# A change to a kernel

A Trainium2 kernel in raw Bass. Each change is traced through the code before it is run; then its result is given, and at the end why.

## The inputs

From the reference program:

~~~python
D_MODEL = 1024
BATCH = 1
SEQ = 1024
DEPTH = 1
HEAD_DIM = 64
Q_BLOCK = 128
EPS = 1e-6
A_HEADS = 8
A_W = A_HEADS * HEAD_DIM
B_HEADS = 8
B_W = B_HEADS * HEAD_DIM
B_Q_RANK = 256
B_KV_RANK = 128
IDX_HEADS = 8
IDX_DIM = 32
IDX_TOPK_MAX = 256
C_GROUPS = ((128, 1), (512, 4), (2048, 16))
C_HEADS_PER_GROUP = 4
C_HEADS = C_HEADS_PER_GROUP * len(C_GROUPS)
C_W = C_HEADS * HEAD_DIM
IN_WIDTHS = (A_W, A_W, A_W, A_HEADS, A_W,
             B_Q_RANK, B_KV_RANK, IDX_DIM, IDX_HEADS, B_W,
             C_W, C_W, C_W, C_W,
             D_MODEL, D_MODEL, D_MODEL)
D_IN = sum(IN_WIDTHS)
kernel_name = "hybrid_fox_dsa_dilated_gated"
F32 = jnp.float32
_drawn_inputs = setup_inputs
def setup_inputs(seed: int = 0) -> dict:
    key = jax.random.key(seed)
    ks = jax.random.split(key, 16)
    nrm = lambda k, shape, fan_in: jax.random.normal(k, shape, F32) * (fan_in ** -0.5)
    return {
        "x": jax.random.normal(ks[0], (BATCH, SEQ, D_MODEL), F32),
        "norm_g": 1.0 + 0.05 * jax.random.normal(ks[1], (DEPTH, D_MODEL), F32),
        "w_in": nrm(ks[2], (DEPTH, D_MODEL, D_IN), D_MODEL),
        "b_forget": 1.0 + 0.5 * jax.random.normal(ks[3], (DEPTH, A_HEADS), F32),
        "g_cq": 1.0 + 0.05 * jax.random.normal(ks[4], (DEPTH, B_Q_RANK), F32),
        "w_uq": nrm(ks[5], (DEPTH, B_Q_RANK, B_W), B_Q_RANK),
        "w_uq_idx": nrm(ks[6], (DEPTH, B_Q_RANK, IDX_HEADS * IDX_DIM), B_Q_RANK),
        "g_ckv": 1.0 + 0.05 * jax.random.normal(ks[7], (DEPTH, B_KV_RANK), F32),
        "w_ukv": nrm(ks[8], (DEPTH, B_KV_RANK, 2 * HEAD_DIM), B_KV_RANK),
        "w_a": nrm(ks[9], (DEPTH, A_W, D_MODEL), A_W),
        "w_b": nrm(ks[10], (DEPTH, B_W, D_MODEL), B_W),
        "w_c": nrm(ks[11], (DEPTH, C_W, D_MODEL), C_W),
        "w_o": nrm(ks[12], (DEPTH, D_MODEL, D_MODEL), D_MODEL),
        "final_g": 1.0 + 0.05 * jax.random.normal(ks[13], (D_MODEL,), F32),
    }
def setup_inputs(seed=0):
    import zlib
    import numpy as np
    out = dict(_drawn_inputs(seed))
    spreads = {}
    factors = {'g_ckv': 6.884}
    for name, (base, spread) in spreads.items():
        noise = np.random.default_rng([zlib.crc32(name.encode()), seed]).standard_normal(out[name].shape)
        drawn = base * np.exp(spread * noise) if base else spread * noise
        out[name] = __import__('jax').numpy.asarray(drawn.astype(out[name].dtype))
    for name, factor in factors.items():
        out[name] = (out[name] * factor).astype(out[name].dtype)
    return out
~~~

## The kernel

This version passes the check below. Parts that the changes do not touch are left out, as marked.

~~~python
from contextlib import ExitStack
import numpy as np
import concourse.bass as bass
from concourse import mybir
P = 128
D = 1024
T = 1024
KC = D // P
TB = T // P
HALF = 512
HD = 64
A_HEADS, B_HEADS, C_HEADS, IDX_HEADS = 8, 8, 12, 8
# ... lines 13 to 23 left out
COL, at = {}, 0
# ... lines 25 to 30 left out
ACTF = mybir.ActivationFunctionType
# ... lines 32 to 34 left out
RATE_B = 0.84
# ... lines 36 to 38 left out
SHARES = 3
PW = 432
NCH = {"a": 4, "b": 4, "c": 6}
def c_slope(h):
    return float(np.float32(2.0 ** (-8.0 * (h + 1) / C_HEADS)))
def build_plan():
    plan, uses, blocks = [], [0] * 4, []
    count = {"ring": 0, "tp": 0, "hs": 0, "S": 0, "L": 0, "unit": 0, "z": 0, "zt": 0, "qk": 0}
    tiles, unit_of_tp, units_seen, last_split = {}, [], [], {}
# ... lines 48 to 50 left out
    def ring():
        count["ring"] += 1
        return use(2 + count["ring"] % 2)
    def nxt(name, n=1):
        count[name] += n
        return count[name] - n
    def step(kind, **kw):
        plan.append((kind, kw))
        return kw
# ... lines 60 to 77 left out
    def tile_pieces(kind, c, src, chunks=KC, parts=1, **kw):
        u = [use(0), use(1)]
        tiles[kind, c] = u
# ... lines 81 to 95 left out
        for base in range(0, chunks, 4):
            nk = min(4, chunks - base)
            last = base + nk == chunks
# ... lines 99 to 116 left out
    def pump(pieces):
        waiting = len(soon)
        owed[0] += pieces
        while owed[0] >= 1 and fill:
            owed[0] -= 1
            flush_later()
            try:
                next(fill[0])
            except StopIteration:
                fill.pop(0)
                owed[0] += 1
                continue
            while waiting and soon:
                waiting -= 1
                soon.pop(0)()
        while waiting and soon:
            waiting -= 1
            soon.pop(0)()
        if not fill:
            owed[0] = 0.0
    def flush():
        while fill:
            pump(1)
        flush_later()
        flush_soon()
    picking = [("bit", n) for n in range(32)] + [("bound", 0), ("above", 0), ("above", 1), ("count", 0), ("equal", 0), ("equal", 1)]
    picking += [(kind, i) for i in range(2, TB) for kind in ("ties", "mask")]
    def pick():
# ... lines 145 to 191 stand in the diff
            if x["br"] == "b" and s == 0:
                next(fill[0])
                owed[0] = 0.5
# ... lines 195 to 209 stand in the diff
                    flush()
                    fill.extend(qkv(br, ch + 1) if ch + 1 < NCH[br] else after())
            def v_turns(ch=ch):
# ... lines 213 to 228 stand in the diff
        for half in range(2):
            step("share_turn", br=br, half=half, use=ring())
    def merge(br):
        n = NCH[br]
        early = EARLY if br == "a" else 0
        for c in range(early, n):
            for piece, _ in enumerate(tile_pieces("z" + br, c, "h", br=br)):
# ... lines 236 to 255 left out
    def turn_back(half, parts, free=None):
# ... lines 257 to 294 left out
    for parts in ((0, 1), (2, 3)):
# ... lines 296 to 357 left out
    assert not picking
    step("phase", name="a")
    attend("a", lambda: [tile_pieces("ea", c, "h") for c in range(EARLY)] + [merge("a")])
    step("phase", name="b")
# ... lines 362 to 368 stand in the diff
    fill.append(merge("b"))
    flush()
    step("phase", name="o")
    first_wo = len(blocks)
    for half in range(2):
        for cc in range(KC):
            blocks.append(dict(kind="wo", nk=4, c=cc, half=half))
# ... lines 376 to 387 left out
    plan = ordered
    return plan, blocks, dict(unit_of_tp=unit_of_tp, units=units_seen, tiles=tiles, first_wo=first_wo)
def hybrid_layer_kernel(nc, x, norm_g, w_in, b_forget, g_cq, w_uq, w_uq_idx, g_ckv, w_ukv, w_a, w_b, w_c, w_o, final_g,
                        out):
    plan, blocks, info = build_plan()
    tiles, units = info["tiles"], info["units"]
    with ExitStack() as ctx:
        def sb(name, shape, dt=F32, es=ctx):
# ... lines 396 to 401 left out
        def at(kib, name, shape, dt=F32):
            with ExitStack() as es:
                if kib:
                    sb(name + "_below", [P, int(kib * 256)], F32, es)
                return sb(name, shape, dt, es)
# ... lines 407 to 422 left out
        Y = {"c": at(0, "yc", [P, 6, T]), "a": at(0, "ya", [P, 4, T]), "b": at(64, "yb", [P, 4, T])}
# ... lines 424 to 426 left out
        def by_turns(tiles, channels):
            return [tiles[ch % len(tiles)] for ch in range(channels)]
        k_c = [hi_lo(k, f"kc{k}") for k in (16, 88, 80)]
        Q = {"c": by_turns([hi_lo(k, f"qc{k}") for k in (24, 36)], NCH["c"]),
             "a": by_turns([hi_lo(k, f"qa{k}") for k in (80, 16)], NCH["a"])}
        K = {"c": [k_c[0], k_c[1], k_c[0], k_c[1], k_c[2],
                   (at(64, "kc_high", [P, T], F32R)[:], at(72, "kc_low", [P, T], F32R)[:])],
             "a": by_turns([hi_lo(k, f"ka{k}") for k in (88, 56)], NCH["a"])}
# ... lines 435 to 441 stand in the diff
        bits, cand, keep, pos, val, thr, over, above, carry, need = (state[:, i, :] for i in range(10))
        pos, val, thr, over, need = (t.bitcast(F32) for t in (pos, val, thr, over, need))
        bmc = at(62, "bmc", [P, 2, 2 * P])
        negc = [at(k, f"negc{k}", [P, T]) for k in (64, 48, 52)]
        khb, qb, srow = at(80, "khb", [P, 2, T], F32R), at(88, "qb", [P, 2, 2, HALF], F32R), at(76, "srow", [P, T])
        statT, natS = at(24, "statT", [8, 3, T]), at(36, "natS", [P, TB, 3, 2, 4])
# ... lines 448 to 464 left out
        share_b = sb("share_b", [P, SHARES, HALF])
        ident = sb("ident", [P, P])
        tri_b = sb("tri_b", [P, P], BF16)
# ... lines 468 to 474 left out
        den = wnat
        top8 = sb("top8", [P, 8])
        nmax = sb("nmax", [P, 8])
        ssq = sb("ssq", [P, TB])
# ... lines 479 to 484 stand in the diff
        banks8 = [slot[0][:, 0:HALF], slot[0][:, HALF:T], slot[1][:, 0:HALF], slot[1][:, HALF:T],
                  bank[2][:], bank[3][:], bank[0][:], bank[1][:]]
        qb_dram = nc.dram_tensor("qb_scratch", [B_HEADS // 2, P, T], F32, kind="Internal").ap()
        kb_dram = nc.dram_tensor("kb_scratch", [P, 2, T], F32R, kind="Internal").ap()
        vb_dram = nc.dram_tensor("vb_scratch", [P, TB, HD], F32, kind="Internal").ap()
        share_dram = {br: nc.dram_tensor(f"share_scratch_{br}", [C_HEADS, T], F32, kind="Internal").ap() for br in "cab"}
        cum_dram = nc.dram_tensor("cum_scratch", [A_HEADS, T], F32, kind="Internal").ap()
# ... lines 492 to 498 left out
        bank_full = [sem(f"bank_full{i}") for i in range(4)]
        bank_free = [sem(f"bank_free{i}") for i in range(4)]
        slot_full, slot_free, logit_ready = sem("slot_full"), sem("slot_free"), sem("logit_ready")
# ... lines 502 to 511 left out
        cum_stored, negc_in = sem("cum_stored"), [sem(f"negc_in{i}") for i in range(4)]
# ... lines 513 to 518 left out
        bias_ready = sem("bias_ready")
# ... lines 520 to 529 left out
        def full(eng, u):
            eng.wait_ge(bank_full[u[0]], u[1] + 1)
        def freed(eng, u):
            eng.wait_ge(bank_free[u[0]], u[1] + 1)
        def claim(pe, u):
            if u[1]:
                pe.wait_ge(bank_free[u[0]], u[1])
# ... lines 537 to 545 left out
        def block_done(eng, n):
            if blocks[n]["last"]:
                full(eng, blocks[n]["done"])
            else:
                eng.wait_ge(w_used, sum(not b["last"] for b in blocks[:n + 1]))
        loads, arrived = [], [0] * RAW
        for n, b in enumerate(blocks):
            rows = slice(b.get("base", 0) * P, (b.get("base", 0) + b["nk"]) * P)
            kind, c = b["kind"], b["c"]
            def cols(w, col, width=P):
# ... lines 556 to 584 left out
        def logit_bias(u, hh):
            if u["br"] == "a":
                return negc[(2 * u["ch"] + hh) % 4][:, 0:u["W"]]
            if u["br"] == "b":
                return score_of(u["b"])
            return bmc[:, hh, 0:P] if u["ch"] // 2 == 2 else bmc[:, hh, 2 * P - u["W"]:2 * P]
        def stats_of(u, hh):
# ... lines 592 to 603 stand in the diff
        for kind, a in plan:
            steps.setdefault(kind, []).append(a)
        last_low = {"w" + br: max(z["hs"] for z in steps["z_split"] if z["br"] == br) + 1 for br in "cab"}
        mix_base = {"a": 0, "b": 2 * KC}
        b_low = max(r["hs"] for r in steps["back"] if r["part"] < 3) + 1
        last_S, last_pv, last_logit = {}, {}, {}
# ... lines 610 to 616 stand in the diff
        stat_uses = [a["use"] for a in steps["stat_turn"]]
        def turned_room(eng, grp):
            if grp["tp"] >= PTS:
                full(eng, info["unit_of_tp"][grp["tp"] - PTS]["pv"])
# ... lines 621 to 634 left out
        def _(sp):
# ... lines 636 to 641 left out
            for j in range(4):
                for at_col, name, width in ((0, "cq", 384), (384, "kidx", 40), (424, "fa", 8)):
                    w = w_in[0, 2 * j * P:(2 * j + 2) * P, COL[name]:COL[name] + width].rearrange("(k p) c -> p k c", p=P)
                    sp.dma_start(pw_raw[:, 2 * j:2 * j + 2, at_col:at_col + width], w).then_inc(nat_in[j], 16)
# ... lines 646 to 666 left out
        def _(pool):
            g = nc.gpsimd
            chain = [0]
            def then(ins):
                chain[0] += 1
                ins.then_inc(pool_consts, 1)
                pool.wait_ge(pool_consts, chain[0])
# ... lines 674 to 701 left out
            for kind, a in plan:
                if kind == "phase":
# ... lines 704 to 714 left out
                    if a["name"] == "c":
                        bias = b_forget[0].rearrange("(o h) -> o h", o=1).to_broadcast([P, A_HEADS])
# ... lines 717 to 813 left out
        def _(pe):
# ... lines 815 to 819 left out
            for kind, a in plan:
# ... lines 821 to 878 left out
                elif kind == "gate_sums":
                    pe.wait_ge(gates_ready, 1)
                    for half, u in enumerate(a["u"]):
# ... lines 882 to 884 left out
                        ins.then_inc(bank_full[u[0]], 1)
                elif kind == "b_k":
                    pe.wait_ge(pw_low, 3)
                    for th, u in enumerate(a["u"]):
                        claim(pe, u)
                        ts = slice(th * HALF, (th + 1) * HALF)
                        split_product(bank[u[0]][:], ukv_hl[:, 0, 0:2, :], ukv_hl[:, 1, 0:2, :], ckv_hl[:, 0, ts],
                                      ckv_hl[:, 1, ts], True, True).then_inc(bank_full[u[0]], 1)
                elif kind == "b_v":
# ... lines 894 to 899 left out
                    ins.then_inc(bank_full[u[0]], 1)
                elif kind in ("b_q", "i_q"):
# ... lines 902 to 906 left out
                    ts, cols = slice(th * HALF, (th + 1) * HALF), slice(a["c"] * P, (a["c"] + 1) * P)
# ... lines 908 to 910 left out
                    ins.then_inc(bank_full[u[0]], 1)
                elif kind == "i_dots":
# ... lines 913 to 915 left out
                    if a["S"] >= 2:
                        pe.wait_ge(slot_free, a["S"] - 1)
# ... lines 918 to 920 left out
                    for i in a["rows"]:
                        W = (i + 1) * P
                        for c0 in range(0, W, HALF):
                            c1 = min(W, c0 + HALF)
# ... lines 925 to 927 left out
                    ins.then_inc(slot_full, 1)
                elif kind == "v_turn":
# ... lines 930 to 936 left out
                    ins.then_inc(bank_full[a["use"][0]], 1)
                elif kind == "logits":
                    br, W = a["br"], a["W"]
                    if br != "b" and a["b"] == 0:
                        for w in "qk":
                            for u in tiles[w + br, a["ch"]]:
# ... lines 943 to 947 left out
                        pe.wait_ge(slot_free, last_slot(a) - 1)
                    if br == "b":
                        tq = slice(a["b"] % 4 * P, (a["b"] % 4 + 1) * P)
                        qt, kt, first = (qb[:, a["b"] // 4, 0, :], qb[:, a["b"] // 4, 1, :]), (khb[:, 0, :], khb[:, 1, :]), 0
# ... lines 952 to 981 stand in the diff
                        first = a["b"] // 2 * 2
# ... lines 983 to 994 stand in the diff
                        pe.wait_ge(slot_free, units_c[-1]["S"] + 1)
                    for j in range(4):
                        b = 4 * a["half"] + j
                        ins = pe.transpose(bank[a["use"][0]][0:8, j * P:(j + 1) * P],
                                           stat[:, a["g"], b].rearrange("p a h -> p (a h)"), ident[:])
                    ins.then_inc(bank_full[a["use"][0]], 1)
                elif kind == "stat_back":
# ... lines 1002 to 1008 left out
                    ins.then_inc(bank_full[a["use"][0]], 1)
                elif kind == "share_turn":
# ... lines 1011 to 1018 left out
                    ins.then_inc(bank_full[a["use"][0]], 1)
                elif kind == "final":
                    pe.wait_ge(slot_free, a["S"])
                    for half in range(2):
# ... lines 1023 to 1026 left out
                        for cc, tb in order:
# ... lines 1028 to 1030 left out
                            if half == 0 and cc == 0 and tb >= 4:
                                b = (2, 3, 0, 1)[tb - 4]
                                pe.wait_ge(bank_free[b], a["uses"][b])
# ... lines 1034 to 1044 left out
        def _(act):
# ... lines 1046 to 1048 left out
            def then(ins):
                chain[0] += 1
                ins.then_inc(act_chain, 1)
                act.wait_ge(act_chain, chain[0])
# ... lines 1053 to 1071 left out
            for kind, a in plan:
# ... lines 1073 to 1079 left out
                elif kind == "x_norm":
# ... lines 1081 to 1083 left out
                    first, last = a["blocks"]
# ... lines 1085 to 1137 left out
                elif kind == "gate_sums":
                    for half, u in enumerate(a["u"]):
                        full(act, u)
                        A(f_cum[:, half * HALF:(half + 1) * HALF], bank[u[0]][0:A_HEADS, :], ACTF.Copy,
                          scale=-1.0).then_inc(bank_free[u[0]], 1)
# ... lines 1143 to 1146 left out
                elif kind == "b_v":
                    u = a["u"][0]
                    full(act, u)
                    A(v_st[:].rearrange("p b d -> p (b d)"), bank[u[0]][:], ACTF.Copy).then_inc(bank_free[u[0]], 1)
                elif kind == "q_split":
                    ch, half = a["ch"], a["half"]
                    act.wait_ge(qb_in[half], 16 * (ch + 1))
                    A(qb[:, half, 0, :], qb[:, half, 1, :].bitcast(F32), ACTF.Copy).then_inc(q_high, 1)
                elif kind in ("b_q", "i_q"):
                    c, th, u = a["c"], a["th"], a["u"]
                    if kind == "b_q":
# ... lines 1158 to 1161 left out
                        dst, scale, done_sem = bq_raw[:], qs[:, c:c + 1], bank_free[u[0]]
                    else:
                        if c:
                            act.wait_ge(kv_spilled, 32)
                        dst, scale, done_sem = iq_hl[c][:, 0, :], 1.0, high_ready
                    full(act, u)
                    A(dst[:, th * HALF:(th + 1) * HALF], bank[u[0]][:], ACTF.Copy, scale=scale).then_inc(done_sem, 1)
                elif kind == "i_dots":
                    act.wait_ge(slot_full, a["S"] + 1)
                    if a["n"] >= RELUS:
                        act.wait_ge(relu_used, a["n"] - RELUS + 1)
                    W = sum((i + 1) * P for i in a["rows"])
                    A(relu_t[:, a["n"] % RELUS, 0:W], slot[a["S"] % 2][:, 0:W], ACTF.Relu).then_inc(slot_free, 1)
                elif kind in ("qc", "qa", "kc", "ka", "vc", "va"):
                    br, what, th = kind[1], kind[0], a["th"]
                    if what == "v" and a["c"] and th == 0:
                        full(act, tiles["V" + br, a["c"] - 1, 1])
                    elif kind == "vc" and th == 0:
                        act.wait_ge(kv_spilled, 32)
                    elif what != "v" and a["c"] >= 2 and th == 0:
                        act.wait_ge(slot_full, last_S[br, a["c"] - 2] + 1)
                    elif br == "a" and a["c"] == 0 and th == 0:
                        act.wait_ge(slot_full, last_S["c", NCH["c"] - (1 if what == "v" else 2)] + 1)
# ... lines 1185 to 1193 left out
                    if what == "v":
                        ins.then_inc(bank_free[th], 1)
                    else:
                        ins.then_inc(qk_high, 1)
                elif kind == "v_turn":
# ... lines 1199 to 1202 left out
                    A(V[br][a["ch"] % 2][:, 4 * a["half"]:4 * a["half"] + 4, :].rearrange("p b c -> p (b c)"), bank[a["use"][0]][:],
                      ACTF.Copy).then_inc(bank_free[a["use"][0]], 1)
                elif kind == "logits":
                    if a["br"] == "c" and a["b"] == 0:
                        g = a["ch"] // 2
                        if a["ch"]:
                            act.wait_ge(logit_ready, last_logit["c", a["ch"] - 1] + 1)
                        else:
                            act.wait_ge(pool_consts, 12)
                        m = band if g < 2 else pairs
                        for hh in range(2):
                            A(bmc[:, hh, 0:m.shape[1]], m, ACTF.Copy,
# ... lines 1215 to 1226 stand in the diff
                    u = a["unit"]
                    for grp in u["groups"][a["groups"]]:
                        b = grp["use"][0]
                        n = len(grp["parts"])
                        full(act, grp["use"])
                        turned_room(act, grp)
                        A(PT[u["br"]][:, grp["tp"] % PTS, 0:n, :].rearrange("p c q -> p (c q)"), bank[b][:, 0:n * P],
                          ACTF.Copy).then_inc(bank_free[b], 1)
# ... lines 1235 to 1241 stand in the diff
                    elif br == "c" and ch // 2 == 1:
# ... lines 1243 to 1249 stand in the diff
                        W = P * (j + 3)
                        A(idle_out[:, 0:W], score_of(j + 2), ACTF.Sign, bias=cand[:, j:j + 1].bitcast(F32), scale=-1.0,
                          accum_out=val[:, j:j + 1]).then_inc(act_counted, 1)
                        counted += 1
                        act.wait_ge(act_counted, counted)
                elif kind == "stat_turn":
                    if a["half"] == 0:
                        full(act, a["use"])
                        y, src = stat_rows(a)
                        A(y, src, ACTF.Copy).then_inc(bank_free[a["use"][0]], 1)
                elif kind == "stat_back":
                    full(act, a["use"])
                    A(natS[:].rearrange("p i g a h -> p (i g a h)"), bank[a["use"][0]][:, 0:TB * 24],
                      ACTF.Copy).then_inc(bank_free[a["use"][0]], 1)
                    act.wait_ge(share_diff, 1)
                    A(eS[:], eS[:], ACTF.Exp).then_inc(share_exp, 1)
                elif kind == "share_turn":
                    full(act, a["use"])
                    n = C_HEADS if a["br"] == "c" else A_HEADS
                    A(share_rows[a["br"]][0:n, a["half"] * HALF:(a["half"] + 1) * HALF], bank[a["use"][0]][0:n, :],
                      ACTF.Copy).then_inc(share_rows_full, 1)
                    act.wait_ge(share_rows_full, 2 * "cab".index(a["br"]) + a["half"] + 1)
                    act.sem_inc(bank_free[a["use"][0]], 1)
                elif kind == "z":
                    br, c, th = a["br"], a["c"], a["th"]
                    full(act, a["u"][th])
                    if a["held"] is not None:
                        act.wait_ge(low_ready, a["held"] + 1)
                    A(tm[:, 2 * th, :], bank[th][:], ACTF.Tanh, scale=0.5).then_inc(z_tanh, 1)
                elif kind == "z_early":
# ... lines 1280 to 1284 left out
                    A(tm_early[:, th, :], bank[th][:], ACTF.Tanh, scale=0.5).then_inc(z_tanh, 1)
                elif kind == "z_split":
                    th = a["th"]
                    act.wait_ge(z_mul, a["zn"] + 1)
                    A(YH[a["br"]][:, a["c"], th * HALF:(th + 1) * HALF], tm[:, 2 * th + 1, :], ACTF.Copy).then_inc(high_ready, 1)
                elif kind == "g":
# ... lines 1291 to 1298 left out
                    A(gate_of(br, c, th), bank[th][:], ACTF.Tanh, scale=0.5).then_inc(bank_free[th], 1)
                elif kind == "m_split":
# ... lines 1301 to 1304 left out
                    A(hs[:, 0, cc, :], mT[:, cc, :], ACTF.Copy, scale=0.25).then_inc(m_high, 1)
                elif kind == "final":
                    for cc in range(KC):
                        if cc >= KC - 2:
                            A(hs[:, 0, cc, :], mT[:, cc, :], ACTF.Copy, scale=0.25).then_inc(m_high, 1)
# ... lines 1310 to 1312 left out
                    for b in range(TB):
                        act.wait_ge(o_free, b + 1)
                        A(junk_o[:, 0:HALF], xo[b][:, 0:HALF], ACTF.Square, accum_out=top8[:, b:b + 1]).then_inc(o_ssq_first, 1)
                        act.wait_ge(res_ready, b + 1)
                        A(junk_o[:, HALF:D], xo[b][:, HALF:D], ACTF.Square, accum_out=ssq[:, b:b + 1]).then_inc(o_ssq, 1)
# ... lines 1318 to 1322 left out
        def _(dve):
# ... lines 1324 to 1326 left out
            def then(ins):
                chain[0] += 1
                ins.then_inc(dve_chain, 1)
                dve.wait_ge(dve_chain, chain[0])
# ... lines 1331 to 1343 left out
            def next_bit(n):
                if n == 0:
                    dve.wait_ge(pool_causal, PICKS)
                    for j in range(PICKS):
                        W = P * (j + 3)
# ... lines 1349 to 1362 left out
            def count(j, op):
                W = P * (j + 3)
# ... lines 1365 to 1373 left out
            for kind, a in plan:
# ... lines 1375 to 1382 left out
                elif kind == "x_norm":
# ... lines 1384 to 1387 left out
                    first, last = a["blocks"]
# ... lines 1389 to 1439 left out
                elif kind == "x_turn":
# ... lines 1441 to 1447 left out
                    ins.then_inc(bank_free[b], 1)
# ... lines 1449 to 1455 left out
                elif kind == "gates":
                    dve.wait_ge(bias_in, 16)
                    v.tensor_tensor(f_sum[:], fnat, f_bias[:, 0:1, :].to_broadcast([P, TB, A_HEADS]), ALU.add).then_inc(
# ... lines 1459 to 1462 left out
                elif kind == "gate_sums":
                    for u in a["u"]:
                        freed(dve, u)
                    v.tensor_tensor_scan(f_cum[:], f_cum[:], f_cum[:], 0.0, ALU.add, ALU.max).then_inc(cum_ready, 1)
                elif kind in ("qc", "kc", "qa", "ka"):
# ... lines 1468 to 1474 left out
                    v.scalar_tensor_tensor(to, src, SCALE if kind[0] == "q" else 1.0, was.bitcast(F32),
                                           ALU.mult, ALU.subtract).then_inc(bank_free[th], 1)
                elif kind == "b_k":
# ... lines 1478 to 1481 left out
                    for th, u in enumerate(a["u"]):
                        dve.wait_ge(low_ready, a["hs"] + th + 1)
                        dve.sem_inc(bank_free[u[0]], 1)
# ... lines 1485 to 1489 left out
                elif kind == "i_q":
# ... lines 1491 to 1495 left out
                    dve.sem_inc(bank_free[u[0]], 1)
                elif kind == "i_dots":
                    dve.wait_ge(slot_free, a["S"] + 1)
# ... lines 1499 to 1501 left out
                    for i in a["rows"]:
                        W, w = (i + 1) * P, wnat[:, i, a["h"]:a["h"] + 1]
# ... lines 1504 to 1506 left out
                        else:
                            ins = v.scalar_tensor_tensor(score_of(i), part, w, score_of(i), ALU.mult, ALU.add)
                        to += W
                    ins.then_inc(relu_used, 1)
                    if a["h"] == IDX_HEADS - 1:
# ... lines 1512 to 1530 stand in the diff
                    for j in range(PICKS):
                        if j not in BY_ACT:
                            then(count(j, ALU.is_lt))
                elif kind == "bound":
                    next_bit(32)
                    then(v.tensor_scalar(above, bits, 0xFFFF, None, ALU.bitwise_and))
                    then(v.tensor_scalar(above, above, 1.0, None, ALU.add))
# ... lines 1538 to 1560 left out
                elif kind == "ties":
                    i, j, W = a["n"], a["n"] - 2, P * (a["n"] + 1)
# ... lines 1563 to 1566 left out
                elif kind == "mask":
                    i, j, W = a["n"], a["n"] - 2, P * (a["n"] + 1)
# ... lines 1569 to 1573 left out
                elif kind == "stat_turn":
                    if a["half"] == 1:
                        full(dve, a["use"])
                        y, src = stat_rows(a)
                        v.tensor_copy(y, src).then_inc(bank_free[a["use"][0]], 1)
                elif kind == "stat_back":
                    freed(dve, a["use"])
                    nm = [natS[:, :, g, 0, :] for g in range(3)]
                    dn = [natS[:, :, g, 1, :] for g in range(3)]
# ... lines 1583 to 1682 left out
def kernel(**inputs):
# ... lines 1684 to 1689 left out
    for name in _INS:
        a = _np.ascontiguousarray(inputs[name])
        arrays[f"in_{name}_dram"] = a
        args.append(nc.dram_tensor(f"in_{name}_dram", a.shape, _mybir.dt.from_np(a.dtype), kind="ExternalInput").ap())
    for i, (shape, dtype) in enumerate(_OUTS):
        dt = _mybir.dt.from_np(_np.dtype(dtype))
        args.append(nc.dram_tensor(f"out_{i}_dram", shape, dt, kind="ExternalOutput").ap())
# ... lines 1697 to 1699 left out
~~~

## The check

Each version is built for the chip and then run in the instruction-level simulator with its race detector on. The run must end, and the outputs must be finite and agree with the reference within bounds. A version can fail by a data race, a semaphore race, a deadlock, NaN or inf, wrong values, a read of memory that it has not written, or a refusal by the build. The simulator fills memory that was never written with NaN and refuses most reads of bytes that still belong to an earlier tile.

## Change 1, to the kernel above

~~~diff
--- before.py
+++ after.py
@@ -145,47 +145,55 @@
         if picking:
             kind, n = picking.pop(0)
             step(kind, n=n)
-    def pair_run(units, before, rate):
-        n = len(units)
+    def pair_run(runs, before, rate):
+        n = len(runs)
         defer[0] = True
         for s in range(n + 2):
             for f in before.get(s, []):
                 f()
             def logits():
-                x = units[s]
-                x["slots"] = 2 if x["W"] > HALF else 1
-                x.update(S=nxt("S", x["slots"]), L=nxt("L", 2), unit=nxt("unit"))
-                units_seen.append(x)
-                plan.append(("logits", x))
-            def turn(x, groups):
-                for g in x["groups"][groups]:
+                run, wide = runs[s], sum(x["W"] for x in runs[s])
+                slots = 2 if wide > HALF else 1
+                first_S, first_L, col = nxt("S", slots), nxt("L", 2 * len(run)), 0
+                for k, x in enumerate(run):
+                    x.update(slots=slots, S=first_S, L=[first_L + k, first_L + len(run) + k], col=col,
+                             last=x is run[-1], run=run, held=runs[s - 1][0] if s else None)
+                    col += x["W"]
+                    units_seen.append(x)
+                    plan.append(("logits", x))
+            def turn(run, groups):
+                for g in run[0]["groups"][groups]:
                     g.update(use=ring(), tp=nxt("tp"))
-                    unit_of_tp.append(x)
-                step("turn", unit=x, groups=groups)
-            between = s < n and s >= 1 and units[s - 1]["W"] > HALF
+                    unit_of_tp.append(run[0])
+                step("turn", unit=run[0], groups=groups)
+            between = 1 <= s < n and runs[s - 1][0]["slots"] == 2
             if s < n and not between:
                 logits()
             if s >= 2:
-                units[s - 2]["pv"] = ring()
-                plan.append(("pv", units[s - 2]))
+                pv = ring()
+                for x in runs[s - 2]:
+                    x["pv"] = pv
+                    plan.append(("pv", x))
             if 1 <= s <= n:
-                x = units[s - 1]
-                parts = [(hh, c) for hh in range(2) for c in range(x["W"] // P)]
-                x["groups"] = [dict(parts=parts[g0:g0 + 4]) for g0 in range(0, len(parts), 4)]
+                parts = [(x["b"], hh, c) for x in runs[s - 1] for hh in range(2) for c in range(x["W"] // P)]
+                groups = [dict(parts=parts[g0:g0 + 4]) for g0 in range(0, len(parts), 4)]
+                for x in runs[s - 1]:
+                    x["groups"] = groups
                 if between:
-                    turn(x, slice(0, 2))
+                    turn(runs[s - 1], slice(0, 2))
                     logits()
-                    turn(x, slice(2, None))
+                    turn(runs[s - 1], slice(2, None))
                 else:
-                    turn(x, slice(0, None))
+                    turn(runs[s - 1], slice(0, None))
             if s < n:
-                plan.append(("exp", units[s]))
-                if units[s]["br"] == "c" and s % 2 == 1:
+                plan.append(("exp", runs[s][-1]))
+                if runs[s][0]["br"] == "c":
                     pick()
-            x = units[min(s, n - 1)]
+            x = runs[min(s, n - 1)][-1]
+            many = len(runs[min(s, n - 1)])
             if s < n and x["br"] == "a" and x["ch"] == NCH["a"] - 1 and x["b"] in (5, 6):
                 step("q_split", ch=0, half=x["b"] - 5)
-            if s < n and x["br"] == "b" and x["ch"] and x["b"] == 2:
+            if s < n and x["br"] == "b" and x["ch"] and x["b"] == 1:
                 step("q_split", ch=x["ch"], half=1)
             if s < n and x["br"] == "b" and x["ch"] + 1 < NCH["b"] and x["b"] == 6:
                 step("q_split", ch=x["ch"] + 1, half=0)
@@ -195,15 +203,15 @@
             elif x["br"] != "b" and s >= n:
                 pump(1 if s == n else 0)
             elif x["br"] == "a" and x["ch"] == NCH["a"] - 1:
-                pump(1 if x["b"] >= 3 else 0)
+                pump(1 + (x["b"] == 3) * 0 if x["b"] >= 3 else 0)
             elif x["br"] == "c" and x["ch"] in (0, NCH["c"] - 1):
-                pump(1.25 if x["ch"] == 0 else 1.375)
+                pump(many * (1.25 if x["ch"] == 0 else 1.375))
             else:
-                pump(2 * rate)
+                pump(many * 2 * rate)
             flush_later()
         defer[0] = False
     def attend(br, after):
-        units, before = [], {}
+        runs, before = [], {}
         for ch in range(NCH[br]):
             def next_fill(ch=ch):
                 if br != "c" or ch:
@@ -213,16 +221,20 @@
                 for half in range(2):
                     tiles["V" + br, ch, half] = ring()
                     step("v_turn", br=br, ch=ch, half=half, use=tiles["V" + br, ch, half])
-            at = len(units)
+            at = len(runs)
             before.setdefault(at, []).append(next_fill)
             before.setdefault(at + 1, []).append(v_turns)
             if br == "a":
                 for h in range(2 * ch, 2 * ch + 2) if ch else ():
-                    before.setdefault(at - 7 + 2 * (h % 2), []).append(lambda h=h: step("gate_row", h=h))
+                    before.setdefault(at - 5 + 2 * (h % 2), []).append(lambda h=h: step("gate_row", h=h))
             for b in range(TB):
                 W = {0: P * min(b + 1, 2), 1: P * (b % 2 + 1), 2: P}[ch // 2] if br == "c" else P * (b + 1)
-                units.append(dict(br=br, ch=ch, b=b, W=W))
-        pair_run(units, before, 0.8)
+                x = dict(br=br, ch=ch, b=b, W=W)
+                if b % 2 and (br == "c" or b < 4):
+                    runs[-1].append(x)
+                else:
+                    runs.append([x])
+        pair_run(runs, before, 0.8)
     def qkv(br, ch, parts=1):
         return [tile_pieces(w + br, ch, "h", parts=parts) for w in "qkv"]
     def share_turns(br):
@@ -362,7 +374,8 @@
     defer[0] = True
     next(fill[0])
     share_turns("a")
-    pair_run([dict(br="b", ch=ch, b=b, W=(b + 1) * P) for ch in range(NCH["b"]) for b in range(TB)], {}, RATE_B)
+    pair_run([[dict(br="b", ch=ch, b=b, W=(b + 1) * P) for b in bs] for ch in range(NCH["b"])
+              for bs in ((0, 1), (2, 3), (4,), (5,), (6,), (7,))], {}, RATE_B)
     share_turns("b")
     flush()
     step("phase", name="b_merge")
@@ -435,7 +448,7 @@
         V = {"c": [at(k, f"vc{k}", [P, TB, P]) for k in (32, 44)], "a": [at(k, f"va{k}", [P, TB, P]) for k in (68, 24)],
              "b": at(96, "vb", [P, TB, HD])}
         VT = {"c": at(48, "vtc", [P, T]), "a": at(72, "vta", [P, T])}
-        PR = {"c": at(52, "pc", [P, 2, 2 * P]), "a": at(28, "pa", [P, 2, T]), "b": at(32, "pb", [P, 2, T])}
+        PR = {"a": at(28, "pa", [P, 2, T]), "b": at(32, "pb", [P, 2, T])}
         PT = {"c": at(54, "ptc", [P, 4, 4, P]), "a": at(36, "pta", [P, 4, 4, P]), "b": at(40, "ptb", [P, 4, 4, P])}
         idle_out, ties = at(96, "idle_out", [P, T], BF16), at(96, "ties", [P, T], F16)
         idle_out8, state = at(71, "idle_out8", [P, 6 * P], U8), at(71.75, "state", [P, 10, PICKS], I32)
@@ -479,6 +492,7 @@
         rstd = sb("rstd", [P, 3, TB])
         qs = sb("qs", [P, B_HEADS // 2])
         negc.insert(1, negc_rows)
+        PR["c"] = share_b[:, 0:2, :]
         fg, junk_o, last_gate = score[:, 0:D], score[:, D:2 * D], score[:, 2 * D:3 * D]
         bank = [psum(f"bank{i}", HALF) for i in range(4)]
         slot = [psum(f"slot{i}", T) for i in range(2)]
@@ -592,12 +606,12 @@
             if u["br"] == "c":
                 h4 = 2 * (u["ch"] % 2) + hh
                 return stat[:, u["ch"] // 2, u["b"], 0, h4:h4 + 1], stat[:, u["ch"] // 2, u["b"], 1, h4:h4 + 1]
-            k, h = (u["L"] + hh) % 8, 2 * u["ch"] + hh
+            k, h = u["L"][hh] % 8, 2 * u["ch"] + hh
             return nmax[:, k:k + 1], den[:, u["b"], h:h + 1]
         def slot_of(u, hh):
             if u["slots"] == 2:
-                return u["S"] + hh, slot[(u["S"] + hh) % 2][:, 0:u["W"]]
-            return u["S"], slot[u["S"] % 2][:, hh * HALF:hh * HALF + u["W"]]
+                return u["S"] + hh, slot[(u["S"] + hh) % 2][:, u["col"]:u["col"] + u["W"]]
+            return u["S"], slot[u["S"] % 2][:, hh * HALF + u["col"]:hh * HALF + u["col"] + u["W"]]
         def last_slot(u):
             return u["S"] + u["slots"] - 1
         steps = {}
@@ -610,7 +624,7 @@
         for u in units:
             last_S[u["br"], u["ch"]] = last_slot(u)
             last_pv[u["br"], u["ch"]] = u["pv"]
-            last_logit[u["br"], u["ch"]] = u["L"] + 1
+            last_logit[u["br"], u["ch"]] = u["L"][1]
         last_share_c = [a["zn"] for a in steps["z_product"] if a["br"] == "c"][-1]
         first_share_a = next(a["k"] for a in steps["share"] if a["br"] == "a")
         units_c = [u for u in units if u["br"] == "c"]
@@ -952,30 +966,34 @@
                     else:
                         tq, qt, kt = slice(a["b"] * P, (a["b"] + 1) * P), Q[br][a["ch"]], K[br][a["ch"]]
                         first = first_key(a)
-                    for c0 in range(0, W, HALF):
-                        c1 = min(W, c0 + HALF)
+                    edges = [0] + [e - a["col"] for e in range(HALF, T, HALF) if a["col"] < e < a["col"] + W] + [W]
+                    for c0, c1 in zip(edges, edges[1:]):
                         for n, (qp, kp) in enumerate(((0, 0), (0, 1), (1, 0))):
                             for hh in range(2):
                                 rows = slice(HD * hh, HD * hh + HD)
                                 ins = pe.matmul(slot_of(a, hh)[1][:, c0:c1], qt[qp][rows, tq],
                                                 kt[kp][rows, first + c0:first + c1], start=n == 0, stop=n == 2)
-                                if n == 2 and c1 == W and (hh or a["slots"] == 2):
+                                if n == 2 and c1 == W and a["last"] and (hh or a["slots"] == 2):
                                     ins.then_inc(slot_full, 1)
                 elif kind == "turn":
                     u = a["unit"]
                     pe.wait_ge(slot_free, last_slot(u) + 1)
+                    col = {x["b"]: x["col"] for x in units if (x["br"], x["ch"]) == (u["br"], u["ch"])}
                     for grp in u["groups"][a["groups"]]:
                         claim(pe, grp["use"])
-                        for j, (row, c) in enumerate(grp["parts"]):
+                        for j, (b, row, c) in enumerate(grp["parts"]):
+                            at_col = col[b] + c * P
                             ins = pe.transpose(bank[grp["use"][0]][:, j * P:(j + 1) * P],
-                                               PR[u["br"]][:, row, c * P:(c + 1) * P], ident[:])
+                                               PR[u["br"]][:, row, at_col:at_col + P], ident[:])
                         ins.then_inc(bank_full[grp["use"][0]], 1)
                 elif kind == "pv":
-                    for grp in a["groups"]:
-                        freed(pe, grp["use"])
-                    if a["br"] != "b":
-                        freed(pe, tiles["V" + a["br"], a["ch"], 1])
-                    claim(pe, a["pv"])
+                    if a["col"] == 0:
+                        for grp in a["groups"]:
+                            freed(pe, grp["use"])
+                        if a["br"] != "b":
+                            freed(pe, tiles["V" + a["br"], a["ch"], 1])
+                        claim(pe, a["pv"])
+                    out = slice(a["b"] % 2 * P, a["b"] % 2 * P + P)
                     n = a["W"] // P
                     first = a["b"] + 1 - n
                     if a["br"] == "c" and a["ch"] // 2 == 1:
@@ -983,12 +1001,13 @@
                     at_part = {part: (grp["tp"] % PTS, j) for grp in a["groups"] for j, part in enumerate(grp["parts"])}
                     for c in range(n):
                         for hh in range(2):
-                            t, j = at_part[hh, c]
+                            t, j = at_part[a["b"], hh, c]
                             cols = slice(HD * hh, HD * hh + HD)
                             values = V["b"][:, c, :] if a["br"] == "b" else V[a["br"]][a["ch"] % 2][:, first + c, cols]
-                            ins = pe.matmul(bank[a["pv"][0]][cols, 0:P], values, PT[a["br"]][:, t, j, :],
+                            ins = pe.matmul(bank[a["pv"][0]][cols, out], values, PT[a["br"]][:, t, j, :],
                                             start=c == 0, stop=c == n - 1)
-                    ins.then_inc(bank_full[a["pv"][0]], 1)
+                    if a["last"]:
+                        ins.then_inc(bank_full[a["pv"][0]], 1)
                 elif kind == "stat_turn":
                     claim(pe, a["use"])
                     if a["g"] == 0 and a["half"] == 0:
@@ -1215,12 +1234,14 @@
                               scale=float(np.float32(c_slope(2 * a["ch"] + hh)) * np.float32(C_GROUPS[g][1]))
                               ).then_inc(bias_ready, 1)
                 elif kind == "exp":
-                    if a["unit"]:
-                        full(act, units[a["unit"] - 1]["groups"][-1]["use"])
+                    if a["held"] is not None:
+                        full(act, a["held"]["groups"][-1]["use"])
                     for hh in range(2):
-                        act.wait_ge(logit_ready, a["L"] + hh + 1)
-                        mx, dn = stats_of(a, hh)
-                        ins = A(PR[a["br"]][:, hh, 0:a["W"]], slot_of(a, hh)[1], ACTF.Exp, bias=mx, scale=-1.0, accum_out=dn)
+                        act.wait_ge(logit_ready, a["L"][hh] + 1)
+                        for x in a["run"]:
+                            mx, dn = stats_of(x, hh)
+                            ins = A(PR[x["br"]][:, hh, x["col"]:x["col"] + x["W"]], slot_of(x, hh)[1], ACTF.Exp, bias=mx,
+                                    scale=-1.0, accum_out=dn)
                         if hh or a["slots"] == 2:
                             ins.then_inc(slot_free, 1)
                 elif kind == "turn":
@@ -1235,7 +1256,7 @@
                 elif kind == "pv":
                     br, ch, b = a["br"], a["ch"], a["b"]
                     full(act, a["pv"])
-                    y, src = Y[br][:, ch, :], bank[a["pv"][0]][:, 0:P]
+                    y, src = Y[br][:, ch, :], bank[a["pv"][0]][:, b % 2 * P:b % 2 * P + P]
                     if br == "c" and ch // 2 == 2:
                         y = y.rearrange("q (u c) -> q c u", c=16)[:, 2 * b:2 * b + 2, :]
                         src = src.rearrange("q (c u) -> q c u", c=2)
@@ -1243,7 +1264,9 @@
                         y = y.rearrange("q (x r) -> q r x", r=4)[:, b // 2, (b % 2) * P:(b % 2 + 1) * P]
                     else:
                         y = y[:, b * P:(b + 1) * P]
-                    A(y, src, ACTF.Copy).then_inc(bank_free[a["pv"][0]], 1)
+                    ins = A(y, src, ACTF.Copy)
+                    if a["last"]:
+                        ins.then_inc(bank_free[a["pv"][0]], 1)
                 elif kind == "bit":
                     act.wait_ge(cand_ready, a["n"] + 1)
                     for j in BY_ACT:
@@ -1512,19 +1535,22 @@
                         dve.wait_ge(relu_used, a["n"] + 1)
                         dve.sem_inc(score_done, len(a["rows"]))
                 elif kind == "logits":
+                    if not a["last"]:
+                        continue
                     for hh in range(2):
-                        slope = 2.0 ** (-(2 * a["ch"] + hh + 1)) if a["br"] == "b" else 1.0
-                        s, o = slot_of(a, hh)
-                        dve.wait_ge(slot_full, s + 1)
-                        if a["br"] == "a" and a["b"] == 0:
-                            dve.wait_ge(negc_in[(2 * a["ch"] + hh) % 4], 16 * (a["ch"] // 2 + 1))
-                        if a["br"] == "c" and a["b"] == 0:
-                            dve.wait_ge(bias_ready, 2 * a["ch"] + hh + 1)
-                        if a["br"] == "a":
-                            diagonal = o[:, a["W"] - P:a["W"]]
-                            then(v.tensor_tensor(diagonal, diagonal, tri_b[:], ALU.add))
-                        v.tensor_tensor_reduce(o, o, logit_bias(a, hh), -slope, 0.0, ALU.add, ALU.min,
-                                               stats_of(a, hh)[0]).then_inc(logit_ready, 1)
+                        dve.wait_ge(slot_full, slot_of(a, hh)[0] + 1)
+                        for x in a["run"]:
+                            slope = 2.0 ** (-(2 * x["ch"] + hh + 1)) if x["br"] == "b" else 1.0
+                            o = slot_of(x, hh)[1]
+                            if x["br"] == "a" and x["b"] == 0:
+                                dve.wait_ge(negc_in[(2 * x["ch"] + hh) % 4], 16 * (x["ch"] // 2 + 1))
+                            if x["br"] == "c" and x["b"] == 0:
+                                dve.wait_ge(bias_ready, 2 * x["ch"] + hh + 1)
+                            if x["br"] == "a":
+                                diagonal = o[:, x["W"] - P:x["W"]]
+                                then(v.tensor_tensor(diagonal, diagonal, tri_b[:], ALU.add))
+                            v.tensor_tensor_reduce(o, o, logit_bias(x, hh), -slope, 0.0, ALU.add, ALU.min,
+                                                   stats_of(x, hh)[0]).then_inc(logit_ready, 1)
                 elif kind == "bit":
                     next_bit(a["n"])
                     dve.wait_ge(cand_ready, a["n"] + 1)
~~~

### Trace

1. Hunks in order.
- `pair_run` works on runs (one or two units): slot counter `S`, stat index `L`, `col`, `last`, `run`, `held`, shared `groups` and `pv`; picks, `q_split` and pump rates follow.
- `attend` pairs all c units and a's b < 4, and moves `gate_row`; phase b pairs (0,1) and (2,3).
- `PR["c"]` moves from offset 52 KiB to `share_b[:, 0:2, :]`.
- `stats_of`, `slot_of` and `last_logit` use list `L` and `col`.
- PE: logits edges, turn and pv column offsets, increments on `last` only. ACT: exp over a run, pv halves. DVE: logits over a run.

2. Widths. c groups 0 and 1 give runs of 128+256=384 or 256+256=512; group 2 gives 256. All are at most `HALF`, so `slots`=1 and each head keeps one 512-column bank. a and b: (0,1) is 384, one slot; (2,3) is 384+512=896, two slots; singles are 640, 768, 896 and 1024, two slots. `PR["c"]` rows hold 512, the a and b rows hold 1024. All fit.

3. Do logits cross a PSUM bank? Unit b=3 has `col`=384, W=512; e=512 lies in 384..896, so `edges`=[0,128,512]: columns 384..512, then 512..896. For b=7, `edges`=[0,512,1024]. Unit b=2 is one 384 piece. No matmul crosses.

4. Does unit 1's `start` damage unit 0 in the same bank? The Trainium skill's PSUM page says that the first-matmul flag clears bits over the bank, not data. Unit 0's three products have all been issued by then, and matmuls start and complete in order. Nothing accumulates onto it later. Row tiles: within a run head 0 and head 1 always write different banks, so the two never meet in one bank there.

5. `slot_full`: the increment needs `a["last"]`, `c1 == W`, n==2 and `(hh or a["slots"] == 2)`. One-slot runs give 1, two-slot runs 2, matching `nxt("S", slots)`. `slot_free` in exp: the last `ins` per head, under the same condition. The counts agree.

6. `logit_ready` order. DVE loops hh, then the run: four increments for a pair. `L=[first_L+k, first_L+2+k]`; exp, on the last unit, waits for `first_L+2`, then `first_L+4`. A single gives first_L+1, first_L+2. ACT thus reads a head's bank only after DVE has finished both units there. For one-slot runs DVE then works on the other bank, for two-slot runs on the other slot. `last_logit` takes `L[1]` of the channel's last unit, the final increment of that channel.

7. Is `nmax` column `L % 8` overwritten too soon? A run uses at most four, so entry L−8 belongs to run r−2 or earlier. PE waits for `slot_free` at `last_slot(a) - 1` before run r's logits: uses up to S−2 for one slot, which includes all of r−2; for two slots, all of r−1. DVE follows through `slot_full`. Ordered.

8. `held` is None at each branch's first run, where the old code waited on the previous branch's last turn. `PR["b"]` (32..40 KiB) overlaps `PR["a"]` (28..36) and `PT["a"]` (36..44). Can b's first exp write early? ACT handles a's last pv, planned at s=n+1, earlier in its own queue, with `full(act, a["pv"])`. That semaphore comes from PE's last pv matmul, issued after every turn of a. So both reads have finished. The same argument covers a after c, so the missing wait is not needed.

9. Within a branch: exp of run r waits for `held["groups"][-1]["use"]`, the last transpose group of r−1. Groups are filled in emission order, so the whole `PR` has been read.

10. `share_b` as `PR["c"]`: can a share load land during c? The load needs `share_dram`, which comes from share rows, made from statistics of all c units. `stat_turn` on PE waits for `units_c[-1]["S"] + 1`, with `slots`=1 the last exp, and can only stand after it. The last transposes come with the s=n turn, and `share_turn` steps follow. The store and load follow those PE instructions, so the reads are done. The share-loading lines are left out; any early use of `share_b` is not visible. It is F32 and defined above the `PR["c"]` line, and `negc` no longer shares 52..54 KiB with it.

11. Turn and `PT`. Run (2,3) has 14 parts, four groups of at most 4; b=7 has 16, four groups. `PTS` is 4 by the shape of `PT`. Slot tp−4 belongs to an earlier run, whose `pv` is planned before this turn (pv of s−2, turn of s−1). `unit_of_tp` holds `run[0]`, which shares the run's `pv`. The column map per (br, ch) is unique in b; b=3, c=3 reads 384+384=768..896, written by exp.

12. pv. PE writes columns `b % 2 * P`; ACT reads the same. Waits stand at `col == 0`, which is met first. ACT's first copy waits on `bank_full`, raised only at `last`, so it does not read while PE writes the second unit. `bank_free` rises once per use, at ACT's last copy; the Trainium skill states ACT's queue is strict FIFO. Singles such as b=5 use columns 128..256 on both sides. Starting flags for the second unit clear only finished sums. `at_part[a["b"], hh, c]` matches the three-part keys.

13. Can PE and ACT deadlock in the new order? Run (0,1) to (2,3): `between` is false, logits(2,3) wait for exp of (0,1), planned at the step before; that exp waits on the turn of the run before, already on PE. After two-slot runs, two groups turn, then logits, then the rest; exp of the next waits for the rest. No cycle.

14. Fill rates. Channel totals in c and a are unchanged: 4×3.2=12.8 in c, 2×3.2+4×1.6=12.8 in a. `va` chunk 0 waits for c's last logits. With channel 5's 2.75 per run, pieces reach 2, 5, 8, 11; if a tile is four pieces, v starts in the last run, after its logits are planned. Piece counts are left out, but 12.8 per three tiles suggests this. `vc` of the next channel waits for `V` of this one, planned at `at + 1`; at most four pieces precede it.

15. Picks: 24 odd steps of 48 units before, 24 runs now. `q_split` half 1 at the (0,1) run comes after b=7 of the previous channel and before b=4. `gate_row` moves to runs 1 and 3 of the previous channel; `negc[h % 4]` was last used two channels back, whose logits are already planned. Their loading waits are left out.

16. DVE `continue` skips units that are not last; b=0 is then handled inside `a["run"]`, with both `negc_in` and `bias_ready` waits kept. ACT still makes `bmc` at b==0.

17. Weighing: no printed line gives a failure. The riskiest new access is exp writing `PR["c"]` in `share_b`, closed by `pe.wait_ge(slot_free, units_c[-1]["S"] + 1)` ahead of the statistics the loads depend on. Unseen uses of `L` or `share_b` remain the doubt. The forecast is a pass.

Verdict before the run: it passes the check (chance of passing: 77 in 100).

### Result

The version passed the check. It also gave the right result on a Trainium2 chip.

## Why change 1 passed

A near version failed with a data race:

~~~text
PsumBankConflict: PSUM bank conflict (core 0): Activation READ(slot0) and the earlier DVE WRITE(slot0) both use PSUM bank 4, partitions 0-31, and nothing orders them: the earlier instruction is DVE instruction #186 and engine Activation is only synchronized with DVE instructions through #183.
[cut]
~~~

From that version to this one (the hunks that bear on the fault; 2 others are left out):

~~~diff
--- before.py
+++ after.py
@@ -155,8 +155,8 @@
                 run, wide = runs[s], sum(x["W"] for x in runs[s])
                 slots = 2 if wide > HALF else 1
-                first_S, col = nxt("S", slots), 0
-                for x in run:
-                    x.update(slots=slots, S=first_S, L=nxt("L", 2), unit=nxt("unit"), col=col, last=x is run[-1],
-                             held=runs[s - 1][0] if s else None)
+                first_S, first_L, col = nxt("S", slots), nxt("L", 2 * len(run)), 0
+                for k, x in enumerate(run):
+                    x.update(slots=slots, S=first_S, L=[first_L + k, first_L + len(run) + k], col=col,
+                             last=x is run[-1], run=run, held=runs[s - 1][0] if s else None)
                     col += x["W"]
                     units_seen.append(x)
@@ -187,6 +187,5 @@
                     turn(runs[s - 1], slice(0, None))
             if s < n:
-                for x in runs[s]:
-                    plan.append(("exp", x))
+                plan.append(("exp", runs[s][-1]))
                 if runs[s][0]["br"] == "c":
                     pick()
@@ -1239,8 +1238,10 @@
                         full(act, a["held"]["groups"][-1]["use"])
                     for hh in range(2):
-                        act.wait_ge(logit_ready, a["L"] + hh + 1)
-                        mx, dn = stats_of(a, hh)
-                        ins = A(PR[a["br"]][:, hh, a["col"]:a["col"] + a["W"]], slot_of(a, hh)[1], ACTF.Exp, bias=mx, scale=-1.0, accum_out=dn)
-                        if a["last"] and (hh or a["slots"] == 2):
+                        act.wait_ge(logit_ready, a["L"][hh] + 1)
+                        for x in a["run"]:
+                            mx, dn = stats_of(x, hh)
+                            ins = A(PR[x["br"]][:, hh, x["col"]:x["col"] + x["W"]], slot_of(x, hh)[1], ACTF.Exp, bias=mx,
+                                    scale=-1.0, accum_out=dn)
+                        if hh or a["slots"] == 2:
                             ins.then_inc(slot_free, 1)
                 elif kind == "turn":
@@ -1535,17 +1536,20 @@
                         dve.sem_inc(score_done, len(a["rows"]))
                 elif kind == "logits":
+                    if not a["last"]:
+                        continue
                     for hh in range(2):
-                        slope = 2.0 ** (-(2 * a["ch"] + hh + 1)) if a["br"] == "b" else 1.0
-                        s, o = slot_of(a, hh)
-                        dve.wait_ge(slot_full, s + 1)
-                        if a["br"] == "a" and a["b"] == 0:
-                            dve.wait_ge(negc_in[(2 * a["ch"] + hh) % 4], 16 * (a["ch"] // 2 + 1))
-                        if a["br"] == "c" and a["b"] == 0:
-                            dve.wait_ge(bias_ready, 2 * a["ch"] + hh + 1)
-                        if a["br"] == "a":
-                            diagonal = o[:, a["W"] - P:a["W"]]
-                            then(v.tensor_tensor(diagonal, diagonal, tri_b[:], ALU.add))
-                        v.tensor_tensor_reduce(o, o, logit_bias(a, hh), -slope, 0.0, ALU.add, ALU.min,
-                                               stats_of(a, hh)[0]).then_inc(logit_ready, 1)
+                        dve.wait_ge(slot_full, slot_of(a, hh)[0] + 1)
+                        for x in a["run"]:
+                            slope = 2.0 ** (-(2 * x["ch"] + hh + 1)) if x["br"] == "b" else 1.0
+                            o = slot_of(x, hh)[1]
+                            if x["br"] == "a" and x["b"] == 0:
+                                dve.wait_ge(negc_in[(2 * x["ch"] + hh) % 4], 16 * (x["ch"] // 2 + 1))
+                            if x["br"] == "c" and x["b"] == 0:
+                                dve.wait_ge(bias_ready, 2 * x["ch"] + hh + 1)
+                            if x["br"] == "a":
+                                diagonal = o[:, x["W"] - P:x["W"]]
+                                then(v.tensor_tensor(diagonal, diagonal, tri_b[:], ALU.add))
+                            v.tensor_tensor_reduce(o, o, logit_bias(x, hh), -slope, 0.0, ALU.add, ALU.min,
+                                                   stats_of(x, hh)[0]).then_inc(logit_ready, 1)
                 elif kind == "bit":
                     next_bit(a["n"])
~~~

A one-slot run of two units now puts both units of one head side by side in one PSUM bank: `slot[u["S"] % 2][:, hh * HALF + u["col"]:hh * HALF + u["col"] + u["W"]]`. The easiest break is ACT reading the first unit there while DVE still writes the second.

The PSUM skill page sets the rule: two engines must be kept apart by bank and quadrant, even on different columns.

Two things keep it. DVE skips units that are not `last`, then for each `hh` runs `for x in a["run"]`. ACT waits `act.wait_ge(logit_ready, a["L"][hh] + 1)` with the last unit's `L`. For a pair the waits are first_L+2 and first_L+4, so both reduces of a head end before either exp of that head. DVE's next writes then fall in the other head's bank or slot.

The near version worked unit by unit and planned one exp per unit, with `L=nxt("L", 2)`. Its wait for unit 0, head 0 covered only that reduce. The message has Activation reading slot0, bank 4, synchronized through DVE #183, against the write of #186. It does not name the units: likely unit 0's exp against unit 1's reduce, head 0.

The kernel before the change gave each unit its own slot use, with narrow heads in separate banks.

The trace in hindsight. The forecast was right. Step 6 decided it: the waits of first_L+2 and first_L+4 were recounted and hold, and it states that ACT reads a head's bank only after DVE has finished both units there. Steps 10, 14 and 15 leaned on left-out lines: the loads into `share_b`, the pieces per tile and the `gate_row` loading waits. Step 7 used a `slot_free` wait whose guard is not printed. The pass settles that the simulator found no fault in the unseen uses of `L` and `share_b`. The chip run adds a right result, not a proof of every ordering.

To carry over. When a change packs two units into one PSUM bank that one engine writes and another reads, check that the reader's wait counts the last write to the whole bank, not only the write to its own columns.
